# A change to a kernel

A Trainium2 kernel in raw Bass. Each change is traced through the code before it is run; then its result is given, and at the end why.

## The inputs

From the reference program:

~~~python
D_MODEL = 1024
BATCH = 1
SEQ = 256
DEPTH = 2
CHUNK = 64
N_A_LAYERS = DEPTH // 2
N_B_LAYERS = DEPTH - N_A_LAYERS
RWKV_HEAD = 64
RWKV_HEADS = D_MODEL // RWKV_HEAD
DECAY_LORA = 64
A_LORA = 64
GATE_LORA = 160
LNX_EPS = 64e-5
DA_HEAD_DIM = 64
DA_HEADS = D_MODEL // (2 * DA_HEAD_DIM)
DA_V_DIM = 2 * DA_HEAD_DIM
ROPE_DIM = DA_HEAD_DIM // 4
ROPE_THETA = 500000.0
Q_BLOCK = 128
SUBLN_EPS = 1e-5
D_FF = ((8 * D_MODEL + 3 * 256 - 1) // (3 * 256)) * 256
NORM_EPS = 1e-6
DEPTH_2 = 1
GRID_W = 64
CTX_LEN = 256
HG_DIM = 128
HG_WIDTH = D_MODEL // 2
HG_HEADS = HG_WIDTH // HG_DIM
MLP_WIDTH = D_MODEL - HG_WIDTH
MLP_HEADS = 4
MLP_DIM = MLP_WIDTH // MLP_HEADS
MLP_CHUNK = 128
SCAN_CHUNK = 32
MIX_WIDTH = HG_WIDTH + MLP_WIDTH
PROJ_WIDTH = 5 * HG_WIDTH + 2 * MLP_WIDTH
D_FF_2 = 2816
CONV_W = 3
EPS = 1e-6
_drawn_inputs = setup_inputs
def setup_inputs(seed=0):
    out = dict(first_inputs(seed))
    for name, value in second_inputs(seed + 1).items():
        if name != "x":
            out[name + "_2"] = value
    return out
def setup_inputs(seed=0):
    import zlib
    import numpy as np
    out = dict(_drawn_inputs(seed))
    spreads = {}
    factors = {'rw_w1': 3.411,
     'rw_w2': 3.428,
     'rw_lnx_w': 4.044,
     'kv_g': 3.62,
     'k_norm_g': 5.536,
     'da_q_norm_g': 5.339,
     'da_lam_q2': 3.422,
     'da_subln_g': 5.789,
     'ctx_2': 8.0,
     'c_ctx_2': 8.0,
     'b_ada_2': 3.47,
     'norm_mix_2': 2.689,
     'norm_ffn_2': 2.844,
     'hg_norm_2': 6.037,
     'sgu_norm_g_2': 4.995,
     'sgu_norm_b_2': 8.0,
     'b_spatial_2': 5.621,
     'conv_b_2': 8.0}
    for name, (base, spread) in spreads.items():
        noise = np.random.default_rng([zlib.crc32(name.encode()), seed]).standard_normal(out[name].shape)
        drawn = base * np.exp(spread * noise) if base else spread * noise
        out[name] = __import__('jax').numpy.asarray(drawn.astype(out[name].dtype))
    for name, factor in factors.items():
        out[name] = (out[name] * factor).astype(out[name].dtype)
    return out
~~~

## The kernel

This version passes the check below. Parts that the changes do not touch are left out, as marked.

~~~python
import concourse.bass as bass
from concourse import mybir
from contextlib import ExitStack
import math
import numpy as np
F32 = mybir.dt.float32
F32R = mybir.dt.float32r
I32 = mybir.dt.int32
ALU = mybir.AluOpType
ACT = mybir.ActivationFunctionType
AXX = mybir.AxisListType.X
P = 128
D = 1024
KT = D // P
S = 256
TT = S // P
CH = 64
FF = 2816
FT = FF // P
LEV = 7
SQUARE = 5
NG = KT
HG = 4
DECAY_SCALE = math.exp(-0.5)
LAM_INIT = 0.8 - 0.6 * math.exp(-0.3 * 1)
NORM_EPS = 1e-6
LNX_EPS = 64e-5
SUBLN_EPS = 1e-5
CHUNK = KT * 512
HALF = CHUNK // 2
RING = 5
SHARED = ("gu0", "gu2")
DVE_SHARE = 6
HIGHS = 3
NBANK = 8
PAIR_N = FT // 2
LAG = 2
PAIRS = [(0, 1), (2, 3), (4, 5), (6, 7)]
CHAIN_BANKS = (0, 1, 2, 3)
SIDE_BANKS = (4, 5, 6, 7)
SCORE_BANKS = (4, 5, 6, 7, 0, 1, 2, 3)
AFTER = {"st": "bonus", "sa1": "vt", "yt": "bkt"}
ACTS = 8
FFN_BANKS = (4, 5, 6, 7)
HEAD_BANKS = (0, 1, 2, 3)
VALUE_BANKS = (4, 5)
# ... lines 47 to 53 stand in the diff
def ctx_units(h):
    return [(d, half) for d, half, t in ctx_pieces(h) if t == TT - 1]
COLS = [("g_mix0", 8), ("g_mix1", 8), ("g_ffn0", 8), ("g_ffn1", 8), ("mu", 48), ("w0", 8), ("a0", 8),
        ("k_k", 8), ("k_a", 8), ("r_k", 8), ("lnx_w", 8), ("lnx_b", 8), ("kv_g", 8), ("norm_mix", 8),
        ("norm_ffn", 8), ("norm_final", 8), ("k_norm", 1), ("q_norm", 1), ("subln", 1), ("hg_norm", 4),
        ("conv_b", FT), ("conv_w", 9 * FT), ("b_ada", 48)]
CONS = [("ident", P), ("ones", P), ("head_sum", P), ("right_left", LEV * P), ("left_right", LEV * P), ("score_mask", 4 * P), ("rope_swap", P), ("cos", S), ("sin", S)]
ROWS = [("sgu_g", 512), ("sgu_b", 512), ("b_spatial", 512), ("lam", 256), ("c", 2 * D)]
def offsets(table):
    at, out = 0, {}
    for name, n in table:
        out[name] = (at, n)
        at += n
    return out, at
COL_AT, NCOL = offsets(COLS)
CON_AT, NCON = offsets(CONS)
ROW_AT, NROW = offsets(ROWS)
W_AT, N_WIDE = offsets([("lora1", 1), ("lora2", 1), ("k", 2), ("r", 2), ("v", 2), ("o", 2), ("gu0", 11), ("kv", 4), ("aq", 2),
                        ("awo", 2), ("gu1", 11), ("ada", 12), ("in", 7), ("mo", 2), ("gu2", 11)])
IN_ORDER = (0, 1, 3, 2, 4, 5, 6)
IN_TOKENS = (3, 6)
def stream():
    out = []
    def wide(stage, n, name=None, first=0):
        out.extend((stage, i, half, "wide", W_AT[name or stage][0] + first + i) for i in range(n) for half in range(2))
    def ffn(n):
        for c in range(PAIR_N):
            out.extend((f"gu{n}", c, half, "wide", W_AT[f"gu{n}"][0] + c) for half in range(2))
            if c >= LAG:
                out.append((f"dn{n}", c - LAG, 0, "down", PAIR_N * n + c - LAG))
        out.extend((f"dn{n}", c, 0, "down", PAIR_N * n + c) for c in range(PAIR_N - LAG, PAIR_N))
    wide("k", 2)
    wide("lora1", 1)
    for stage, i, half in (("v", 0, 0), ("v", 0, 1), ("r", 0, 0), ("v", 1, 0), ("v", 1, 1), ("r", 0, 1), ("r", 1, 0), ("r", 1, 1)):
        out.append((stage, i, half, "wide", W_AT[stage][0] + i))
# ... lines 89 to 92 left out
    wide("av", 2, "kv", 2)
    wide("ctx", 3, "in")
# ... lines 95 to 104 left out
def unit_shape(stage, i):
    if stage == "lora1":
        return KT // 2, 288
    if stage[:2] == "dn":
        return 2, D
    if stage in ("v", "av", "ctx") or (stage == "in" and i in IN_TOKENS):
        return KT // 2, 512
    return KT, S
def build(nc, wide, down, x_t, ctx_t, cols, cons, rows, w_sp, out):
    with ExitStack() as ctx:
# ... lines 115 to 123 left out
        def sem(name):
            if name not in sems:
                sems[name] = ctx.enter_context(nc.semaphore(name))
# ... lines 127 to 136 left out
        ring_r = rounded("ring_r", "ring", [P, RING, HALF])
        part = [rounded(f"part{i}", f"buf{i}", [P, KT, S]) for i in range(12)]
        banks = [ctx.enter_context(nc.psum_tensor(f"bank{i}", [P, 512], F32)) for i in range(NBANK)]
        def pcol(name, i=0, n=1):
            return col[:, COL_AT[name][0] + i:COL_AT[name][0] + i + n]
        def const(name, i=0, n=P):
            return con[:, CON_AT[name][0] + i:CON_AT[name][0] + i + n]
        def flat(t):
            return t[:, :, :].rearrange("p a b -> p (a b)")
        def piece(t, j):
            return flat(t)[:, 512 * j:512 * (j + 1)]
        def prow(name):
            if name == "lam":
                return tiny[:, 384:640]
            return work[:, 0, 1 + ROW_AT[name][0] // 512, :]
        ident = const("ident")
        jobs = {}
        uses = [0] * NBANK
        turn = {}
        def place_at(key, b):
            jobs[key] = (b, uses[b])
            uses[b] += 1
        def place(key, among=tuple(range(NBANK))):
            turn[among] = turn.get(among, -1) + 1
            place_at(key, among[turn[among] % len(among)])
        unit_end = {}
        mids = [0]
        def unit_mid(stage, i, half):
            mids[0] += 1
            unit_end[UNIT_NO[(stage, i, half)]] = ("unit_used", mids[0])
        def unit_job(stage, i, half, key):
            unit_end[UNIT_NO[(stage, i, half)]] = key
        def plan_proj(name):
            for c in range(2):
# ... lines 171 to 179 stand in the diff
            for c in range(PAIR_N):
                for i in range(2):
                    place(("gu", n, 2 * c + i), FFN_BANKS)
                    unit_job(f"gu{n}", c, i, ("gu", n, 2 * c + i))
                for key in after_gate(c):
                    place(key, FFN_BANKS)
                if c == LAG:
                    for j in range(KT // 2):
                        place_at(("dn", n, j), j)
                if c >= LAG:
                    unit_mid(f"dn{n}", c - LAG, 0)
            for key in after_first:
                place(key, FFN_BANKS)
            for c in range(PAIR_N - LAG, PAIR_N):
                unit_job(f"dn{n}", c, 0, ("dn", n, KT // 2 - 1))
        place(("norm", 0))
        plan_proj("k")
        for i in range(4):
            place(("l1", i))
        unit_job("lora1", 0, 0, ("l1", 3))
        unit_job("lora1", 0, 1, ("l1", 3))
        for cb in range(KT):
            place(("l2", cb))
        def plan_r(p, among):
            place(("r", p), among)
            unit_job("r", p // 2, p % 2, ("r", p))
        plan_tokens("v", 0, [("v", 0), ("v", 1)])
        place(("kksum", 0))
        plan_r(0, tuple(range(NBANK)))
        plan_tokens("v", 1, [("v", 2), ("v", 3)])
        for p, pair in enumerate(PAIRS):
            nxt = p + 1 < len(PAIRS)
            for g in pair:
                for j in range(4):
                    place(("sc", g, j), SCORE_BANKS)
            if p == 0:
                for what in ("bonus", "bkt", "vt"):
                    place((what, 0), SIDE_BANKS)
            if nxt:
                plan_r(p + 1, SIDE_BANKS)
            for l in range(1, LEV):
                for what in ("y", "dx") if l < SQUARE else ("y", "dx", "xt") if l < LEV - 1 else ("y", "dxt"):
                    for g in pair:
                        place((what, g, l), CHAIN_BANKS)
                if l == 1 and nxt:
                    place(("kksum", p + 1), SIDE_BANKS)
            for what in ("q0", "sa0", "st", "q1", "sa1", "yt"):
                for g in pair:
                    place((what, g), CHAIN_BANKS)
                if what in AFTER and nxt:
                    place((AFTER[what], p + 1), SIDE_BANKS)
                if what in ("sa0", "q1") and p >= 2:
                    place(("l2g", 2 * (p - 2) + (what == "q1")), SIDE_BANKS)
        for n in ("ymean", "yvar"):
            for j in range(4):
                place((n, j))
        plan_proj("o")
        place(("norm", 1))
        plan_ffn(0, lambda c: [("norm", 2)] if c == 10 else ())
        place(("norm", 3))
        plan_proj("ak")
        plan_proj("aq")
        for n in ("aksum", "aqsum"):
# ... lines 243 to 252 stand in the diff
                    place(("ctx", d, t), CTX_BANKS)
                if t == TT - 1:
                    unit_job("ctx", d, 1, ("ctx", d, 1)) if half else unit_mid("ctx", d, 0)
# ... lines 256 to 261 stand in the diff
                for i in range(2):
# ... lines 263 to 270 stand in the diff
        place(("norm", 4))
        plan_ffn(1, lambda c: [("csum", d, t) for d in range(2) for t in range(TT)] if c == 4 else
                 [("cstate", d) for d in range(2)] if c == 7 else ())
        place(("norm", 5))
        def plan_in(d):
            if d in IN_TOKENS:
                plan_tokens("in", d, [("in", d, 0), ("in", d, 1)])
            else:
                for j in range(2):
                    place(("in", d, j))
                    unit_job("in", d, j, ("in", d, j))
        for d in range(4):
            plan_in(d)
        for t in range(TT):
            place(("diag", t))
        for d in range(3, 7):
            if d > 3:
                plan_in(d)
            for l in (2 * (d - 3), 2 * (d - 3) + 1):
                if l < LEV:
                    for t in range(TT):
                        for dr in range(2):
                            place(("lv", l, dr, t))
        for d in range(2):
            place(("cross", d))
        for name in ("go", "gsum", "z"):
            for j in range(2):
                place((name, j))
        plan_proj("mo")
        place(("norm", 6))
        plan_ffn(2)
        place(("norm", 7))
        full = [sem(f"bank_full{b}") for b in range(NBANK)]
        free = [sem(f"bank_free{b}") for b in range(NBANK)]
        slot_full = [sem(f"slot_full{r}") for r in range(RING)]
# ... lines 306 to 343 left out
        SPLITS = ["mix0", "mix1", "mix2", "mix3", "mix5", "mix4", "y", "ffn0", "hc", "hkv", "hq", "ao", "ffn1", "hx", "mix", "ffn2"]
        LOW_BUF = {"mix0": 2, "mix1": 3, "mix2": 6, "mix3": 5, "mix4": 3, "mix5": 10, "y": 7, "ffn0": 0, "hc": 11, "hkv": 0, "hq": 2,
                   "ao": 9, "ffn1": 0, "hx": 0, "mix": 3, "ffn2": 0}
        HIGH_BUF = {"mix0": 10, "mix1": 11, "mix2": 8, "mix3": 7, "mix4": 8, "mix5": 11, "y": 10, "ffn0": 1, "hc": 10, "hkv": 1, "hq": 3,
                    "ao": 2, "ffn1": 1, "hx": 1, "mix": 9, "ffn2": 1}
# ... lines 349 to 373 left out
        k_sq, q_sq, ao_sq = buf[7], buf[9], buf[3]
# ... lines 375 to 419 left out
        one_col, eps_norm, eps_lnx, eps_sub = (tiny[:, i:i + 1] for i in (188, 189, 190, 191))
# ... lines 421 to 433 left out
        with nc.Block() as block:
            @block.sync
            def _(sp):
# ... lines 437 to 442 left out
                for u, (stage, i, half, which, at) in enumerate(UNITS):
# ... lines 444 to 449 left out
                    k, n = unit_shape(stage, i)
                    if which == "down":
                        src = down[at].rearrange("p (k n) -> p k n", n=n)
                    elif n == S:
# ... lines 454 to 462 left out
            def _(pe):
# ... lines 464 to 471 left out
                def arrived(stage, i, half):
                    u = UNIT_NO[(stage, i, half)]
                    pe.wait_ge(sem("unit_low"), u + 1)
                    if stage in SHARED:
                        pe.wait_ge(sem("unit_low_rest"), FT * SHARED.index(stage) + 2 * i + half + 1)
# ... lines 477 to 515 left out
                def tokens(stage, i, keys, x, first, which=(0, 1)):
                    for half in which:
                        w = arrived(stage, i, half)
                        if not half:
                            for t in range(TT):
                                open_bank(keys[t])
                        both = [(k, t) for k in range(KT // 2) for t in range(TT)] if first else [(k, t) for t in range(TT) for k in range(KT // 2)]
                        for k, t in both:
# ... lines 524 to 526 left out
                            last = split_mm(bank_of(keys[t])[:, :], tile_of(x, kt, slice(t * P, (t + 1) * P)), [z[:, k, :] for z in w],
                                            kt == 0, kt == KT - 1)
                            if kt == KT - 1:
                                close(last, keys[t])
# ... lines 531 to 641 left out
                for p, pair in enumerate(PAIRS):
# ... lines 643 to 700 left out
                    for what in ("q0", "sa0", "st", "q1", "sa1", "yt"):
                        for g in pair:
# ... lines 703 to 710 left out
                            elif what != "q0":
# ... lines 712 to 726 left out
                            elif what in ("sa0", "sa1"):
# ... lines 728 to 732 left out
                            elif what == "st":
# ... lines 734 to 766 left out
                tokens("av", 0, [("av", 0), ("av", 1)], "hkv", False)
                for i, name in enumerate(("akrot", "aqrot")):
                    sums_over(name, const("rope_swap"), (ak_t, aq_t)[i], lambda j: pe.wait_ge(sem("head_normed"), i + 1))
                tokens("av", 1, [("av", 2), ("av", 3)], "hkv", False)
# ... lines 771 to 773 left out
                        o = i * CH
                        for qt in range(2):
                            last = mm(bank[:, Q_COLS[qt]], aq_t[o:o + CH, h, qt * P:(qt + 1) * P], ak_t[o:o + CH, h, 0:(qt + 1) * P], start=True, stop=True)
                        close(last, ("s", h, i))
                def turn_probs(h):
                    pe.wait_ge(sem("prob_ready"), 2 * h + 2)
                    bank = open_bank(("pt", h))
                    for i in range(3):
                        last = nc.tensor.transpose(bank[:, i * P:(i + 1) * P], prob[:, h % 2, 0, i * P:(i + 1) * P], ident)
                    close(last, ("pt", h))
                def values(h):
                    wait_freed(pe, ("pt", h))
                    bank = open_bank(("ao", h))
                    t_ = prob_t[:, h % 2, :]
                    mm(bank[:, 0:S], av_tok[:, 0, h * P:(h + 1) * P], t_[:, 0:S], start=True, stop=False)
                    close(mm(bank[:, P:S], av_tok[:, 1, h * P:(h + 1) * P], t_[:, S:S + P], start=False, stop=True), ("ao", h))
                def context(pieces):
                    for d, half, t in pieces:
                        w = arrived("ctx", d, half)
                        key = ("ctx", d, t)
                        bank = bank_of(key) if half else open_bank(key)
                        for k in range(KT // 2):
                            kt = KT // 2 * half + k
                            wait_part("hc", kt)
                            last = split_mm(bank[:, :], tile_of("hc", kt, slice(t * P, (t + 1) * P)), [z[:, k, :] for z in w], kt == 0, kt == KT - 1)
                        if half:
                            close(last, key)
                        elif t == TT - 1:
                            last.then_inc(sem("unit_used"), 1)
                def sum_heads(j):
                    pe.wait_ge(sem("ao_sq"), j + 1)
                    bank = open_bank(("aosum", j))
                    close(mm(bank[:, :], const("ones"), piece(ao_sq, j), start=True, stop=True), ("aosum", j))
                pe.wait_ge(sem("roped"), 2)
                scores_of(0)
# ... lines 809 to 814 stand in the diff
                        if h % 2 == 0:
                            pe.wait_ge(sem("roped"), (h + 2) // 2 + 2)
# ... lines 817 to 824 stand in the diff
                norm(4)
                def context_states(c):
                    if c == 4:
                        pe.wait_ge(sem("ctx_log"), 1)
                        for d in range(2):
                            tri = const("score_mask", (0, 2)[d] * P)
                            for t in range(TT):
                                bank = open_bank(("csum", d, t))
                                other = t == d
                                last = mm(bank[:, :], tri, f_c[:, d, t, :], start=True, stop=not other)
                                if other:
                                    last = mm(bank[:, :], const("ones"), f_c[:, d, 1 - t, :], start=False, stop=True)
                                close(last, ("csum", d, t))
                    if c == 7:
                        pe.wait_ge(sem("ctx_k"), 1)
                        for d in range(2):
                            bank = open_bank(("cstate", d))
                            for h in range(HG):
                                for t in range(TT):
                                    last = mm(bank[:, h * P:(h + 1) * P], k_c[:, d, t, h * P:(h + 1) * P], v_c[:, t, h * P:(h + 1) * P],
                                              start=t == 0, stop=t == TT - 1)
                            close(last, ("cstate", d))
                feed_forward(1, context_states)
                norm(5)
                def in_proj(d):
                    if d in IN_TOKENS:
                        tokens("in", d, [("in", d, 0), ("in", d, 1)], "hx", False)
                        return
                    for j in range(2):
                        w = arrived("in", d, j)
                        bank = open_bank(("in", d, j))
                        close(unit_columns(bank, w, "hx", d + j == 0), ("in", d, j))
                def level(l):
                    pe.wait_ge(sem("wgt_ready"), l + 1)
                    for t in range(TT):
# ... lines 860 to 921 left out
            def _(eng):
# ... lines 923 to 938 left out
                def ahead(stage, i, half):
                    split_to(UNIT_NO[(stage, i, half)] + HIGHS + 1)
                def part_of(name, j):
                    eng.wait_ge(sem("part_raw"), part_value(name, j))
                    act_(piece(high_of(name), j), piece(value_of(name), j), ACT.Copy).then_inc(sem("part_high"), 1)
                def parts(name):
                    for j in range(4):
                        part_of(name, j)
# ... lines 947 to 962 left out
                def tokens_out(stage, c, keys, dst):
                    ahead(stage, c, 0)
                    for t in range(TT):
                        wait_full(eng, keys[t])
                        release(act_(dst(t), bank_of(keys[t])[:, :], ACT.Copy), keys[t])
                    ahead(stage, c, 1)
                def rsqrt_of(jobs_out, n, eps, signal):
                    log_table()
                    for key, dst in jobs_out:
                        wait_full(eng, key)
                        release(act_(dst, bank_of(key)[:, :], ACT.Ln, scale=1.0 / n, bias=eps), key)
                    for key, dst in jobs_out:
                        wait_freed(eng, key)
                        act_(dst, dst, ACT.Exp, scale=-0.5).then_inc(sem(signal), 1)
# ... lines 977 to 1074 left out
                for p, pair in enumerate(PAIRS):
# ... lines 1076 to 1084 left out
                    for l in range(1, LEV):
# ... lines 1086 to 1095 left out
                        if nxt:
                            if l == 1:
                                ahead("r", (p + 1) // 2, (p + 1) % 2)
                            elif l == 2:
                                key_log(p + 1)
                            elif l == 3:
                                key_root(p + 1)
                            elif l == 4:
                                decay_now(p + 1)
                            elif l == 5:
# ... lines 1106 to 1129 left out
                rsqrt_of([(("yvar", j), piece(y_sq, j)) for j in range(4)], CH, eps_lnx, "y_root")
# ... lines 1131 to 1145 left out
                    eng.wait_ge(sem("c_in"), 16 * (3 - n))
                    act_(silu_row[:, 0:n, :], silu_row[:, 0:n, :], ACT.Silu).then_inc(sem("silu_c"), 1)
                def context_norm(c):
                    if c == 0:
                        silu_of(2)
                    if c == 9:
                        eng.wait_ge(sem("ctx_in"), 16)
                        eng.wait_ge(sem("ada_done"), 2 * ADA_BOTH)
                        for j in range(4):
                            square(2, ctx_r, j)
                    if c == 10:
                        log_table()
                        root(2)
                ffn(0, context_norm)
                parts("hc")
                down(0, 3)
                parts("hkv")
                parts("hq")
                for name, dst, sq in (("ak", ak_t, k_sq), ("aq", aq_t, q_sq)):
                    for j in range(5):
                        if j < 4:
                            wait_full(eng, (name, j))
                            release(act_(piece(dst, j), bank_of((name, j))[:, :], ACT.Copy), (name, j))
                            ahead(name, j // 2, j % 2)
                        if j:
                            wait_freed(eng, (name, j - 1))
                            act_(piece(sq, j - 1), piece(dst, j - 1), ACT.Square).then_inc(sem("head_sq"), 1)
                rsqrt_of([((name, j), piece(sq, j)) for name, sq in (("aksum", k_sq), ("aqsum", q_sq)) for j in range(4)],
                         CH, eps_norm, "head_root")
                for c in range(2):
                    tokens_out("av", c, [("av", 2 * c), ("av", 2 * c + 1)], lambda t: av_tok[:, t, 512 * c:512 * (c + 1)])
                eng.wait_ge(sem("lam_in"), 1)
                act_(lam_t, lam_t, ACT.Exp).then_inc(sem("lam_exp"), 1)
                def square_heads(j):
# ... lines 1180 to 1187 stand in the diff
                def exps(h):
                    eng.wait_ge(sem("max_ready"), h + 1)
                    if h >= 2:
                        wait_full(eng, ("pt", h - 2))
                    for i in range(2):
                        key = ("s", h, i)
                        for qt in range(2):
                            n = 2 * qt + i
                            ins = act_(prob[:, h % 2, i, Q_COLS[qt]], bank_of(key)[:, Q_COLS[qt]], ACT.Exp, scale=ISS,
                                       bias=mx[:, h % 2, n:n + 1], accum_out=sums[:, h % 2, n:n + 1])
                            release(ins, key) if qt else own.go(ins)
                def context_out(pieces):
                    for d, half, t in pieces:
                        if half:
                            key = ("ctx", d, t)
                            wait_full(eng, key)
                            release(act_(v_c[:, t, :] if d == 2 else f_c[:, d, t, :], bank_of(key)[:, :], ACT.Copy), key)
                        if t == TT - 1:
# ... lines 1206 to 1227 stand in the diff
                ahead("awo", 1, 1)
                load_c(eng, 1)
                def context_gates(c):
                    if c == 0:
                        silu_of(1)
                    if c == 1:
                        for d in range(2):
                            for t in range(TT):
                                wait_freed(eng, ("ctx", d, t))
                        act_(ck, cf, ACT.Sigmoid, scale=-1.0).then_inc(sem("gate_k"), 1)
                        eng.wait_ge(sem("gate_abs"), 1)
                        own.step(act_(c_log, c_log, ACT.Exp, scale=-1.0))
                        act_(c_log, c_log, ACT.Ln, bias=one_col).then_inc(sem("gate_log1p"), 1)
                    if c == 4:
                        for d in range(2):
                            for t in range(TT):
                                wait_full(eng, ("csum", d, 1))
                                release(act_(f_c[:, d, t, :], bank_of(("csum", d, t))[:, :], ACT.Exp), ("csum", d, t))
                    if c == 7:
                        for d in range(2):
                            wait_full(eng, ("cstate", d))
                            release(act_(state[:, d, :], bank_of(("cstate", d))[:, :], ACT.Copy), ("cstate", d))
                        eng.dma_start(wsp, w_sp).then_inc(sem("wsp_in"), 16)
                        eng.dma_start(work[:, 0, 1:4, :].rearrange("p a b -> p (a b)"), rows[0:1, 0:1536].partition_broadcast(P))\
                           .then_inc(sem("rows_in"), 16)
                ffn(1, context_gates)
                down(1, 5)
                parts("hx")
                def in_out(d, dst):
                    for j in range(2):
                        key = ("in", d, j)
                        wait_full(eng, key)
                        release(act_(dst[:, 2 * j:2 * j + 2, :].rearrange("p a b -> p (a b)"), bank_of(key)[:, :], ACT.Copy), key)
                        ahead("in", d, j)
# ... lines 1262 to 1287 left out
                for d in range(3, 7):
                    if d == 3:
                        tokens_out("in", d, [("in", d, 0), ("in", d, 1)], lambda t: v_x[:, t, :])
                    elif d == 6:
# ... lines 1292 to 1318 left out
                rsqrt_of([(("gsum", j), o_sq[:, 2 * j:2 * j + 2, :].rearrange("p a b -> p (a b)")) for j in range(2)], P, eps_norm, "go_root")
# ... lines 1320 to 1350 left out
            def _(pool):
# ... lines 1352 to 1355 left out
                def low_rest(stage, f):
                    u = UNIT_NO[(stage, f // 2, f % 2)]
# ... lines 1358 to 1361 left out
                def rests_to(stage, u):
                    while rests[0] < FT and UNIT_NO[(stage, rests[0] // 2, rests[0] % 2)] - HIGHS <= u:
                        low_rest(stage, rests[0])
# ... lines 1365 to 1416 left out
            def _(eng):
# ... lines 1418 to 1431 left out
                def ahead(stage, i, half):
                    split_to(UNIT_NO[(stage, i, half)] + HIGHS + 1)
                def low_piece(name, j):
                    eng.wait_ge(sem("part_high"), part_value(name, j))
                    v.tensor_tensor(piece(low_of(name), j), piece(value_of(name), j), piece(high_of(name), j).bitcast(F32), ALU.subtract).then_inc(sem("part_low"), 1)
                def lows(name):
                    for j in range(4):
                        low_piece(name, j)
# ... lines 1440 to 1446 left out
                def norm_apply(src, name, gain_col):
                    for kt in range(KT):
                        emit(v.scalar_tensor_tensor(value_of(name)[:, kt, :], src[:, kt, :], gain_col(kt), rstd[:, :], ALU.mult, ALU.mult), kt)
                        if kt % 2 and kt >= 3:
                            low_piece(name, kt // 2 - 1)
                    low_piece(name, 3)
# ... lines 1453 to 1488 left out
                for ap, value in ((one_col, 1.0), (eps_lnx, LNX_EPS), (eps_sub, SUBLN_EPS)):
# ... lines 1490 to 1611 left out
                for p, pair in enumerate(PAIRS):
# ... lines 1613 to 1633 left out
                    for l in range(1, LEV):
# ... lines 1635 to 1650 left out
                        if nxt:
                            if l == 1:
                                decay_scan(p + 1)
                            elif l == 2:
                                key_floor(p + 1)
                                decay_centre(p + 1)
                            elif l == 3:
                                decay_ends(p + 1)
                            elif l == 4:
                                keys_unit(p + 1)
                            elif l == 5:
# ... lines 1662 to 1691 left out
                for j in range(4):
# ... lines 1693 to 1701 left out
                    if j:
                        low_piece("y", j - 1)
                low_piece("y", 3)
                add_resid("o")
                def modulation(n):
# ... lines 1707 to 1709 left out
                    for e in range(2):
                        w = ada_w(c, half)[:, e, :]
                        for which in range(2 if c < ADA_BOTH else 1):
                            own.step(v.scalar_tensor_tensor(flat(buf[6])[:, 0:D], w, 1.0, silu_row[:, which, :], ALU.mult, ALU.mult,
                                                            accum_out=ada[:, 4 * c + 2 * half + e, which:which + 1]))
# ... lines 1715 to 1720 left out
                def gain_of(i, which, part, g):
                    own.step(v.scalar_tensor_tensor(gain[:, 8 * i:8 * i + 8].unsqueeze(2), ada[:, 8 * part:8 * part + 8, which:which + 1], 1.0,
                                                    pcol(g, 0, 8).unsqueeze(2), ALU.add, ALU.mult))
                def modulated(src, name, i, which, part):
                    for j in range(4):
# ... lines 1726 to 1728 left out
                        if j:
                            low_piece(name, j - 1)
                        own.settle()
                        for kt in (2 * j, 2 * j + 1):
                            emit(v.tensor_scalar(value_of(name)[:, kt, :], value_of(name)[:, kt, :], ada[:, 8 * part + kt, which:which + 1], None,
                                                 ALU.add), kt)
                    low_piece(name, 3)
# ... lines 1736 to 1749 left out
                lam4 = prow("lam").rearrange("p (a b n) -> p a b n", a=2, b=2)
                own.step(v.tensor_tensor(lam_tmp, lam4[:, :, 0, :], lam4[:, :, 1, :], ALU.mult))
                v.tensor_reduce(lam_t, lam_tmp, AXX, ALU.add).then_inc(sem("lam_in"), 1)
                own.go(v.tensor_scalar(sub_col, pcol("subln"), 1.0 - LAM_INIT, None, ALU.mult))
                for name in ("ak", "aq"):
                    for j in range(4):
                        ahead(name, j // 2, j % 2)
                def head_norm(i):
                    z, rs = (ak_t, aq_t)[i], (k_sq, q_sq)[i]
                    eng.wait_ge(sem("head_root"), 4 * i + 4)
                    v.scalar_tensor_tensor(flat(z), flat(z), pcol(("k_norm", "q_norm")[i]), flat(rs), ALU.mult, ALU.mult)\
                        .then_inc(sem("head_normed"), 1)
                    eng.wait_ge(sem("head_normed"), i + 1)
                def rope_turned(i, j):
                    key = (("akrot", "aqrot")[i], j)
                    wait_full(eng, key)
                    release(v.tensor_tensor(turn_t[:, 2 * j:2 * j + 2, :], bank_of(key)[:, :].rearrange("p (a n) -> p a n", a=2),
                                            spread(const("sin", 0, S), [P, 2, S]), ALU.mult), key)
                def rope_keys():
                    for j in range(4):
                        rope_turned(0, j)
                    own.step(v.tensor_tensor(ak_t[:, :, :], ak_t[:, :, :], spread(const("cos", 0, S), [P, KT, S]), ALU.mult))
                    for j in range(4):
                        wait_freed(eng, ("akrot", j))
                    v.tensor_tensor(flat(ak_t), flat(ak_t), flat(turn_t), ALU.add).then_inc(sem("roped"), 1)
                    eng.wait_ge(sem("roped"), 1)
                def rope_queries(j):
                    z = aq_t[:, 2 * j:2 * j + 2, :]
                    rope_turned(1, j)
                    own.step(v.tensor_tensor(z, z, spread(const("cos", 0, S), [P, 2, S]), ALU.mult))
                    wait_freed(eng, ("aqrot", j))
                    v.tensor_tensor(piece(aq_t, j), piece(aq_t, j), piece(turn_t, j), ALU.add).then_inc(sem("roped"), 1)
                head_norm(0)
                head_norm(1)
                ahead("av", 0, 0)
# ... lines 1785 to 1793 stand in the diff
                    for i in range(2):
                        key = ("s", h, i)
                        wait_full(eng, key)
                        own.step(v.memset(bank_of(key)[0:CH, :].rearrange("p (a n) -> p a n", n=2 * P)[:, :, CH:P], MASKED))
                        for qt in range(2):
                            n = 2 * qt + i
                            own.go(v.tensor_reduce(mx[:, h % 2, n:n + 1], bank_of(key)[:, Q_COLS[qt]], AXX, ALU.max))
                    own.settle()
                    v.tensor_scalar(mx[:, h % 2, :], mx[:, h % 2, :], -ISS, None, ALU.mult).then_inc(sem("max_ready"), 1)
                def attend_probs(h):
                    for i in range(2):
                        wait_freed(eng, ("s", h, i))
                    own.step(v.reciprocal(sums[:, h % 2, :], sums[:, h % 2, :]))
                    odd = sums[:, h % 2, :].rearrange("p (q i) -> p q i", i=2)[:, :, 1:2]
                    own.step(v.tensor_scalar(odd, odd, neg_lam, None, ALU.mult))
                    for qt in range(2):
                        p0 = prob[:, h % 2, 0, Q_COLS[qt]]
                        own.go(v.tensor_scalar(p0, p0, sums[:, h % 2, 2 * qt:2 * qt + 1], None, ALU.mult))
                    own.settle()
                    for qt in range(2):
                        p0, p1 = (prob[:, h % 2, i, Q_COLS[qt]] for i in range(2))
                        v.scalar_tensor_tensor(p0, p1, sums[:, h % 2, 2 * qt + 1:2 * qt + 2], p0, ALU.mult, ALU.add)\
                            .then_inc(sem("prob_ready"), 1)
                def attend_out(h):
                    wait_full(eng, ("ao", h))
                    release(v.tensor_copy(ao_t[:, h, :], bank_of(("ao", h))[:, 0:S]), ("ao", h))
                def scale_heads(j):
                    eng.wait_ge(sem("ao_root"), j + 1)
                    for kt in (2 * j, 2 * j + 1):
# ... lines 1823 to 1845 stand in the diff
                low_piece("ao", 3)
                add_resid("awo")
                def side1(f):
                    c = f // 2 if f % 2 else -1
                    if 0 <= f - 2 < 2 * (ADA_ALL - ADA_BOTH):
                        modulation(f - 2 + 2 * ADA_BOTH)
                    if c == 0:
                        for d in range(2):
                            for t in range(TT):
                                wait_freed(eng, ("ctx", d, t))
                                wait_full(eng, ("ctx", 2, t))
                        v.scalar_tensor_tensor(c_log, cf, -1.0, cf, ALU.mult, ALU.max).then_inc(sem("gate_abs"), 1)
                    if c == 2:
                        eng.wait_ge(sem("gate_log1p"), 1)
                        eng.wait_ge(sem("gate_k"), 1)
                        v.scalar_tensor_tensor(cf, cf, 0.0, c_log, ALU.min, ALU.subtract).then_inc(sem("ctx_log"), 1)
                    if c == 6:
                        for d in range(2):
                            for t in range(TT):
                                wait_freed(eng, ("csum", d, t))
                        v.tensor_tensor(ck, ck, cf, ALU.mult).then_inc(sem("ctx_k"), 1)
                ffn(1, "g_ffn1", side1)
                modulation_out(ADA_BOTH, ADA_ALL - ADA_BOTH)
                gain_of(0, 0, 1, "norm_mix")
                gain_of(1, 0, 4, "norm_ffn")
                down_resid(1, plain_add)
                norm_root(5)
                modulated(resid, "hx", 0, 0, 0)
                down_ahead(1)
                for d in range(2):
                    for j in range(2):
                        ahead("in", d, j)
                for d in range(2):
                    for t in range(TT):
# ... lines 1880 to 2102 left out
~~~

## The check

Each version is built for the chip and then run in the instruction-level simulator with its race detector on. The run must end, and the outputs must be finite and agree with the reference within bounds. A version can fail by a data race, a semaphore race, a deadlock, NaN or inf, wrong values, a read of memory that it has not written, or a refusal by the build. The simulator fills memory that was never written with NaN and refuses most reads of bytes that still belong to an earlier tile.

## Change 1, to the kernel above

~~~diff
--- before.py
+++ after.py
@@ -47,7 +47,8 @@
 CTX_BANKS = (6, 7)
 HEADS = 8
 CTX_PIECES = [(d, half, t) for d in range(3) for half in range(2) for t in range(TT)]
-CTX_TAKEN = (0, 2, 3, 5, 6, 8, 9, 10, 11)
+CTX_TAKEN = (2, 3, 4, 6, 7, 8, 9, 10, 11)
+SUMS_AT = 6
 MASKED = -1e30
 def ctx_pieces(h):
     return CTX_PIECES[CTX_TAKEN[h]:CTX_TAKEN[h + 1]]
@@ -171,9 +172,9 @@
                 for j in range(2):
                     place((name, 2 * c + j))
                     unit_job(name, c, j, (name, 2 * c + j))
-        def plan_tokens(stage, c, keys):
+        def plan_tokens(stage, c, keys, among=tuple(range(NBANK))):
             for key in keys:
-                place(key)
+                place(key, among)
             unit_mid(stage, c, 0)
             unit_job(stage, c, 1, keys[-1])
         def plan_ffn(n, after_gate=lambda c: (), after_first=()):
@@ -243,10 +244,10 @@
             for j in range(4):
                 place((n, j))
         plan_tokens("av", 0, [("av", 0), ("av", 1)])
-        for n in ("akrot", "aqrot"):
+        for n, among in (("akrot", (0, 1, 2, 3)), ("aqrot", (6, 7, 4, 5))):
             for j in range(4):
-                place((n, j))
-        plan_tokens("av", 1, [("av", 2), ("av", 3)])
+                place((n, j), among)
+        plan_tokens("av", 1, [("av", 2), ("av", 3)], (2, 3))
         def plan_ctx(pieces):
             for d, half, t in pieces:
                 if half == 0:
@@ -256,6 +257,7 @@
         for h in range(2):
             for i in range(2):
                 place(("s", h, i), HEAD_BANKS)
+        plan_ctx(CTX_PIECES[:CTX_TAKEN[0]])
         for h in range(HEADS):
             place(("pt", h), VALUE_BANKS)
             if h + 2 < HEADS:
@@ -263,8 +265,9 @@
                     place(("s", h + 2, i), HEAD_BANKS)
             plan_ctx(ctx_pieces(h))
             place(("ao", h), VALUE_BANKS)
-            if h % 2 and h >= 3:
-                place(("aosum", (h - 3) // 2), VALUE_BANKS)
+            if h == SUMS_AT:
+                for j in range(3):
+                    place(("aosum", j), VALUE_BANKS)
         plan_ctx(CTX_PIECES[CTX_TAKEN[HEADS]:])
         place(("aosum", 3), VALUE_BANKS)
         plan_proj("awo")
@@ -809,6 +812,7 @@
                 scores_of(1)
                 for i in range(4):
                     wait_freed(pe, ("av", i))
+                context(CTX_PIECES[:CTX_TAKEN[0]])
                 for h in range(HEADS):
                     turn_probs(h)
                     if h + 2 < HEADS:
@@ -817,8 +821,9 @@
                         scores_of(h + 2)
                     context(ctx_pieces(h))
                     values(h)
-                    if h % 2 and h >= 3:
-                        sum_heads((h - 3) // 2)
+                    if h == SUMS_AT:
+                        for j in range(3):
+                            sum_heads(j)
                 context(CTX_PIECES[CTX_TAKEN[HEADS]:])
                 sum_heads(3)
                 project("awo", "ao")
@@ -1180,8 +1185,8 @@
                     wait_freed(eng, ("ao", 2 * j))
                     wait_freed(eng, ("ao", 2 * j + 1))
                     act_(piece(ao_sq, j), piece(ao_t, j), ACT.Square).then_inc(sem("ao_sq"), 1)
-                def root_heads(j):
-                    rsqrt_of([(("aosum", j), piece(ao_sq, j))], P, eps_sub, "ao_root")
+                def root_heads(which):
+                    rsqrt_of([(("aosum", j), piece(ao_sq, j)) for j in which], P, eps_sub, "ao_root")
                 def move_pt(h):
                     wait_full(eng, ("pt", h))
                     release(act_(prob_t[:, h % 2, 0:3 * P], bank_of(("pt", h))[:, 0:3 * P], ACT.Copy), ("pt", h))
@@ -1206,22 +1211,22 @@
                             ahead("ctx", d, half)
                 exps(0)
                 exps(1)
+                context_out(CTX_PIECES[:CTX_TAKEN[0]])
                 for h in range(HEADS):
                     move_pt(h)
                     if h + 2 < HEADS:
                         exps(h + 2)
+                    if h == HEADS - 1:
+                        root_heads(range(3))
                     context_out(ctx_pieces(h))
-                    if h % 2 == 0:
-                        if h >= 4:
-                            part_of("ao", (h - 4) // 2)
-                        if h >= 2:
-                            square_heads((h - 2) // 2)
-                    elif h >= 3:
-                        root_heads((h - 3) // 2)
+                    if h % 2 == 0 and h >= 2:
+                        square_heads((h - 2) // 2)
+                part_of("ao", 0)
+                square_heads(3)
+                part_of("ao", 1)
+                part_of("ao", 2)
                 context_out(CTX_PIECES[CTX_TAKEN[HEADS]:])
-                square_heads(3)
-                part_of("ao", 2)
-                root_heads(3)
+                root_heads([3])
                 part_of("ao", 3)
                 project_resid("awo", 4)
                 parts("ffn1")
@@ -1785,9 +1790,8 @@
                 ahead("av", 0, 1)
                 rope_keys()
                 ahead("av", 1, 0)
-                for j in range(4):
-                    rope_queries(j)
-                ahead("av", 1, 1)
+                rope_queries(0)
+                rope_queries(1)
                 eng.wait_ge(sem("lam_exp"), 1)
                 own.step(v.tensor_scalar(neg_lam, lam_t[:, 1:2], lam_t[:, 0:1], -LAM_INIT, ALU.subtract, ALU.add))
                 def attend_scores(h):
@@ -1823,23 +1827,28 @@
                         emit(v.scalar_tensor_tensor(ao_t[:, kt, :], ao_t[:, kt, :], sub_col, ao_sq[:, kt, :], ALU.mult, ALU.mult), kt)
                 attend_scores(0)
                 attend_scores(1)
+                ahead("av", 1, 1)
+                rope_queries(2)
                 for h in range(HEADS):
                     attend_probs(h)
+                    if h == 0:
+                        rope_queries(3)
+                        ahead("ctx", 0, 0)
                     if h >= 1:
                         attend_out(h - 1)
                     if h + 2 < HEADS:
                         attend_scores(h + 2)
-                    if h % 2 == 0 and h >= 4:
-                        scale_heads((h - 4) // 2)
-                    if h % 2 and h >= 5:
-                        low_piece("ao", (h - 5) // 2)
                     if h >= 1:
                         for d, half in ctx_units(h - 1):
                             ahead("ctx", d, half)
-                attend_out(7)
-                scale_heads(2)
+                scale_heads(0)
                 for d, half in ctx_units(HEADS - 1):
                     ahead("ctx", d, half)
+                scale_heads(1)
+                attend_out(7)
+                low_piece("ao", 0)
+                scale_heads(2)
+                low_piece("ao", 1)
                 low_piece("ao", 2)
                 scale_heads(3)
                 ahead("ctx", 2, 1)
~~~

### Trace

1. The diff, hunk by hunk.
- `CTX_TAKEN` becomes (2,3,4,6,7,8,9,10,11), and `SUMS_AT = 6` is new.
- `plan_tokens` takes `among`.
- akrot goes to banks 0-3, aqrot to (6,7,4,5), and av 2/3 to (2,3).
- The plan places the first two ctx pieces before the head loop. It places aosum 0, 1 and 2 together at h == 6 on `VALUE_BANKS`.
- PE: `context(CTX_PIECES[:2])` runs before the loop, and three `sum_heads` calls follow `values(6)`.
- ACT: `root_heads` takes a list. It is called with range(3) at h == 7 and with [3] at the end. `square_heads` and `part_of` are moved.
- DVE: `rope_queries(2)` and `(3)` are delayed, `ahead("av", 1, 1)` moves, `ahead("ctx", 0, 0)` is added, and scale and low pieces move behind the loop.

2. Context pieces. Piece index is 4d + 2·half + t. Before the loop come 0 and 1, which are unit (0,0). The loop then takes: h=0 piece 2; h=1 piece 3; h=2 pieces 4,5; h=3 piece 6; h=4 piece 7; h=5 piece 8; h=6 piece 9; h=7 piece 10. Piece 11 is the tail. Plan, PE and ACT all slice with the same table, and the order of `unit_mid` equals PE's order of `unit_used` increments: av(1,0), ctx(0,0), ctx(1,0), ctx(2,0). `ctx_units(h)` gives DVE (0,1) from h=1, (1,0) from h=2, (1,1) from h=4, (2,0) from h=6 and (2,1) from the tail. Unit (0,0) belongs to no h, and the added `ahead("ctx", 0, 0)` supplies it. All units are covered once.

3. Do the splits arrive in time? Call av(0,0) unit a. Then ctx(0,0) is a+4 and ctx(2,1) is a+9. `ahead` reads `split_to(UNIT_NO + HIGHS + 1)`, that is, through three units further on if the bound is exclusive. `ahead("av",1,0)` reaches a+5, which covers PE's early context(0,0). `ahead("av",1,1)` reaches a+6, used at h=2. `ahead("ctx",0,0)` at h=0 reaches a+7, used at h=3. `ahead(0,1)`, issued by DVE at h=2, reaches a+8, used at h=5. `ahead(1,0)` at h=3 reaches a+9, used at h=7. No cycle is seen here.

4. Early banks. aqrot j sits on 6,7,4,5. ctx(0,0) and ctx(0,1) open banks 6 and 7, which `rope_queries(0)` and `(1)` release before any attend work. pt0 needs bank 4, released by `rope_queries(2)`. PE's `turn_probs(0)` waits for `prob_ready` 2 from `attend_probs(0)`, which DVE issues after `rope_queries(2)`. ao0 needs bank 5, released by `rope_queries(3)` right after `attend_probs(0)`. Neither release waits on PE's later work. This closes.

5. Do the delayed rotations still precede their scores? The wait is `roped >= (h + 2) // 2 + 2` at even h. At h=0 it is 3, for heads 2 and 3: keys 1, q0 2, q1 3. At h=2 it is 4, from q2. At h=4 it is 5, from q3, issued at h=0. `aq_t` is read in the right order. `turn_t` now stays live until h=0 while ACT may write `prob`. Whether those two share bytes is decided in left-out lines, so this stays open.

6. Value banks. `place` rotates by `turn[among]` over (4,5), two placements per head. At h=6 the count stands at index 12: pt6 → 4, ao6 → 5. Then the new loop places aosum0 → 4, aosum1 → 5, aosum2 → 4. At h=7: pt7 → 5, ao7 → 4, then aosum3 → 5. Three sums on two banks make aosum2 the next user of aosum0's bank. Who frees aosum0 before aosum2 opens?

7. PE at h=6 runs:
`values(h)` / `if h == SUMS_AT:` / `for j in range(3): sum_heads(j)`.
`sum_heads(j)` waits for `ao_sq` j+1, then does `open_bank(("aosum", j))`.
- ao_sq 1, 2 and 3 come from ACT's `square_heads(0)`, `(1)` and `(2)` at h=2, 4 and 6. The last needs ao4 and ao5 freed, and DVE's `attend_out(5)` at h=6 does that. These arrive.
- aosum0 on bank 4 needs pt6 released by `move_pt(6)`. This arrives.
- aosum1 on bank 5 needs ao6 released by `attend_out(6)` at DVE h=7. `attend_probs(7)` stands before it and needs s(7,·) freed by ACT's `exps(7)`, done at h=5. This arrives.
- aosum2 on bank 4 needs aosum0 released.

8. The only reader of aosum0 is `rsqrt_of`, whose Ln carries `release(..., key)`, called by `root_heads(range(3))`. On ACT that call sits at h == 7:
`move_pt(h)` / `if h + 2 < HEADS: exps(h + 2)` / `if h == HEADS - 1: root_heads(range(3))`.
So `move_pt(7)` comes first, and it begins `wait_full(eng, ("pt", 7))`. pt7 is closed by PE's `turn_probs(7)`, the first call of PE's h=7 and so behind `sum_heads(2)`.

9. Could `wait_full` for pt7 be met by another increment? pt7 is on bank 5, after aosum1 in that bank's job list. The full count it needs is one more than aosum1's, and no further job closes on bank 5 until pt7 does. No release on ACT precedes it either: after ACT's h=6 come only `move_pt(6)`, `context_out` of piece 9 and `square_heads(2)`. The cycle is:
PE `open_bank(aosum2)` → bank 4 release of aosum0 → ACT `root_heads` → ACT `move_pt(7)` → bank 5 full for pt7 → PE `turn_probs(7)`, behind `open_bank(aosum2)`.
The body of `open_bank` is left out. `jobs[key] = (b, uses[b])`, the `bank_free` semaphores and the `release` calls show that bank reuse is guarded by that count. The Trainium skill's PSUM page also asks for a semaphore guard by bank, since two engines on one bank and quadrant collide.

10. Does the old order show the same shape? There aosum j was placed singly at h=3, 5 and 7, and `root_heads` followed in the same h. Each sum was freed before the next one on its bank. The batch of three is what changed.

11. Remaining places. After the loop DVE runs `scale_heads(0)`, which waits for `ao_root` 1 from `root_heads`, and that is never reached. With the cycle cut, its order against ACT's `part_of("ao", 0)`, `square_heads(3)` and DVE's `attend_out(7)` would be consistent: ACT's part 0 needs only scale 0, and square 3 needs `attend_out(7)` behind scale 1. No second cycle is seen there.

12. Weighing. The possible aliasing of `turn_t` with later buffers rests on unseen lines. The three-way wait at aosum2 is certain on every schedule, since each engine's order is fixed by its program. PE and ACT are expected to stop in head 6/7, with DVE following at `scale_heads(0)`. The forecast is a deadlock.

Verdict before the run: it deadlocks (chance of passing: 4 in 100).

### Result

The version deadlocked.

~~~text
DeadlockException: Deadlock detected!
simulate(): machine quiescent with 32 timeline(s) still parked — deadlock:
  core 0 I-10839: parked on SemWait { wait: SyncWait { sync_type: semaphore, id: 105, ant_name: Some("bank_full5"), wait_mode: sem_ge_imm, wait_value: Some(32), wait_reg: None }, receive_overhead_ns: 8 }
  core 0 I-11792: parked on SemWait { wait: SyncWait { sync_type: semaphore, id: 103, ant_name: Some("bank_full3"), wait_mode: sem_ge_imm, wait_value: Some(57), wait_reg: None }, receive_overhead_ns: 8 }
  core 0 I-13395: parked on SemWait { wait: SyncWait { sync_type: semaphore, id: 184, ant_name: Some("ao_root"), wait_mode: sem_ge_imm, wait_value: Some(1), wait_reg: None }, receive_overhead_ns: 7 }
[cut]
~~~

## Trying a fix

Steps 7 to 9 found this: the `bank_full5` wait for 32 fits ACT's `move_pt(7)`, and `ao_root` for 1 is DVE's `scale_heads(0)`. PE's line is cut. Three sums on `VALUE_BANKS` are the fault; `HEAD_BANKS`, idle after head 7's scores, gives each its own bank.

~~~diff
--- before.py
+++ after.py
@@ -268,5 +268,5 @@
             if h == SUMS_AT:
                 for j in range(3):
-                    place(("aosum", j), VALUE_BANKS)
+                    place(("aosum", j), HEAD_BANKS)
         plan_ctx(CTX_PIECES[CTX_TAKEN[HEADS]:])
         place(("aosum", 3), VALUE_BANKS)
~~~

The sixteen score jobs leave the rotation at bank 0, so the three sums take banks 0, 1 and 2, whose scores `exps(6)` and `exps(7)` release by h = 5. PE then reaches `turn_probs(7)` without a root. In `VALUE_BANKS`, pt7 takes 4, ao7 takes 5 and aosum3 takes 4; each earlier user is released in time. The later increments are ordered after the counted ones. The main risk is `turn_t` sharing bytes with a buffer written early, which the deadlock may have hidden. Chance of passing: 77 in 100.

The patched version passed the check.

The run confirms that nothing deadlocks and that results stay within bounds; the patched version was not run on a chip. The patch cures the fault: it takes the three batched sums off `VALUE_BANKS` (`aosum3` stays there), adds no wait, and gives up no overlap and no part of the change's batching. `root_heads(range(3))` right after ACT's `square_heads(2)` would be another place to mend (not run). The forecast's risk over `turn_t` did not show in this simulation.

## Why change 1 failed

The code's rule is that a bank is reused in job order: its next opener waits for the previous job's reader, and each engine keeps its own program order. `jobs[key] = (b, uses[b])` and the `bank_free` counts carry it.

Before the change a single sum was placed per odd head from h = 3 on, and ACT read it in that same h, ahead of its next `move_pt`. The cycle lies in semaphore waits and program order, so a chip would hang too (not run).

The trace in hindsight. Steps 6 to 9 decided it. Step 12's "three-way wait" is false: the cycle in step 9 has two engines, PE and ACT; DVE only waits behind it. Step 9's sentence "No release on ACT precedes it either: after ACT's h=6 come only" is also wrong as worded: the calls it lists stand inside ACT's h=6, and `move_pt(6)` does release pt6. None of them releases aosum0, so the cycle stands. Step 3 assumed that `split_to` has an exclusive bound, and step 9 inferred `open_bank`, whose body is left out. The patched version passed, which settles, for this simulation only, step 5's doubt about `turn_t` and `prob`, and shows no deadlock in step 3's split order or step 11's tail order. The park on `bank_full3` at 57 is not explained by the trace.

To carry over. When several jobs are batched on a small bank rotation, check that the reader which frees the first job is not queued behind a wait for something the producer issues only after the batch.
